# A change to a kernel

A Trainium2 kernel in raw Bass. Each change is traced through the code before it is run; then its result is given, and at the end why.

## The inputs

From the reference program:

~~~python
D_MODEL = 1024
BATCH = 1
SEQ = 256
DEPTH = 2
N_MIXERS = 3
NORM_EPS = 1e-6
ROPE_THETA = 500000.0
NEG_INF = -1e30
POS_OFFSET_MAX = 4096
DILATED_PAIRS = ((128, 1), (512, 4), (2048, 16))
A_GROUPS = len(DILATED_PAIRS)
A_HEAD_DIM = 128
A_HEADS = D_MODEL // A_HEAD_DIM
ROT_DIM = A_HEAD_DIM // 4
B_HEAD_DIM = 64
B_HEADS = D_MODEL // B_HEAD_DIM
B_DECAY_LORA = 64
B_ICLR_LORA = 64
B_GATE_LORA = 128
B_N_MU = 8
B_DECAY_SCALE = math.exp(-0.5)
B_GN_EPS = 64e-5
C_HEADS = D_MODEL // 64
C_Q_LORA = 384
C_KV_LORA = 128
C_NOPE = 64
C_ROPE = ROT_DIM
C_V = 64
Q_BLOCK = 128
D_FF = 2816
N_EXPERTS = 8
TOP_K = 2
D_FF_EXPERT = 3584
kernel_name = "hybrid_dilated_rwkv7_mla_moe_encoder"
~~~

The reference program's inputs, by name, type and shape:

~~~text
x: float32 [1, 256, 1024]
positions: int32 [1, 256]
ln_mix: float32 [2, 1024]
ln_ffn: float32 [2, 1024]
a_wqkv: float32 [1, 1024, 9216]
a_qk_norm: float32 [1, 2, 3, 128]
a_wo: float32 [1, 1024, 1024]
b_mu: float32 [1, 8, 1024]
b_wrkv: float32 [1, 3, 1024, 1024]
b_w0: float32 [1, 2, 1024]
b_w1: float32 [1, 2, 1024, 64]
b_w2: float32 [1, 2, 64, 1024]
b_a0: float32 [1, 2, 1024]
b_a1: float32 [1, 2, 1024, 64]
b_a2: float32 [1, 2, 64, 1024]
b_g1: float32 [1, 1024, 128]
b_g2: float32 [1, 128, 1024]
b_kk: float32 [1, 1024]
b_ka: float32 [1, 1024]
b_rk: float32 [1, 1024]
b_lnx: float32 [1, 2, 1024]
b_wo: float32 [1, 1024, 1024]
c_wa: float32 [0, 1024, 544]
c_qa_norm: float32 [0, 384]
c_kva_norm: float32 [0, 128]
c_wq_b: float32 [0, 384, 1536]
c_wkv_b: float32 [0, 128, 2048]
c_qk_norm: float32 [0, 2, 96]
c_wo: float32 [0, 1024, 1024]
f_w13: float32 [1, 1024, 5632]
f_w2: float32 [1, 2816, 1024]
m_router: float32 [1, 1024, 8]
m_w13: float32 [1, 8, 1024, 7168]
m_w2: float32 [1, 8, 3584, 1024]
~~~

## The kernel

This version passes the check below. Parts that the changes do not touch are left out, as marked.

~~~python
import collections
import math
from contextlib import ExitStack
import numpy as np
import concourse.bass as bass
from concourse import mybir
F32 = mybir.dt.float32
I32 = mybir.dt.int32
ALU = mybir.AluOpType
ACT = mybir.ActivationFunctionType
AX = mybir.AxisListType.X
P = 128
D = 1024
S = 256
# ... lines 15 to 25 left out
RH = 64
RQ = 256
NQ = D // RQ
RHD = D // RH
COLS = (slice(0, RH), slice(RH, P))
QUADS = tuple(slice(32 * a, 32 * a + 32) for a in range(4))
LORA = 64
GN_EPS = 64e-5
DECAY = math.exp(-0.5)
BLK = 16
SLOT = 4096
WORDS = 57040
UPS = 3 * (FFE // 512)
R = 6
RQ_SLOTS = 4
# ... lines 41 to 43 left out
U_QKV = 18
U_AWO = 2
U_FF = 17
FF_UPS = FF // 256
# ... lines 48 to 52 left out
U_EXPERT = 21
GE = FFE // 256
# ... lines 55 to 72 left out
C_ROOM = C_RANK + EXPERTS
C_FORCE = C_ROOM + 2 * EXPERTS
C_ALL = C_FORCE + EXPERTS
U16, UOFF, L16, LOFF, UI, US, LI, LS = range(8)
def constants():
# ... lines 78 to 99 left out
    first, last = (i < P // 2)[:, None].astype(np.float32), (i >= P // 2)[:, None].astype(np.float32)
# ... lines 101 to 109 left out
    def link(self, ins):
        self.n += 1
        ins.then_inc(self.sem, 1)
        self.eng.wait_ge(self.sem, self.n)
# ... lines 114 to 121 left out
def build(nc, x_in, xp_in, pos_in, const_in, mask_in, vec_in, rows_in, qk_rows, qk_cols, wqkv, awo, wrkv, w0, w1, w2, a0, a1, a2,
          g1, g2, bwo, fw13, fw2, router, mw13, mw2, out):
    ctx = ExitStack()
    with ctx:
        arena = ctx.enter_context(nc.sbuf_tensor("arena", [P, WORDS], F32))
        ps = ctx.enter_context(nc.psum_tensor("ps", [P, 8, 512], F32))
# ... lines 128 to 132 left out
            def take(self, *shape, parts=P):
                n = math.prod(shape)
                v = arena[0:parts, self.at:self.at + n]
                self.at += n
                assert self.at <= self.end, (self.at, self.end)
                if len(shape) > 1:
                    names = "abcd"[:len(shape)]
                    v = v.rearrange(f"p ({' '.join(names)}) -> p {' '.join(names)}",
                                    **{n: s for n, s in zip(names, shape)})
                return v
# ... lines 143 to 213 left out
        assert m.at <= WORDS - 3 * SLOT
        m = Region(WORDS - 3 * SLOT, WORDS)
        dense_slot, late_slot, tenth = (m.take(SLOT) for _ in range(3))
        LATE_AT = m.at - 2 * SLOT
# ... lines 218 to 221 left out
        loraT = [m.take(S, parts=LORA + 1) for _ in range(4)]
        sgT = m.take(S)
        after_pre = m.at
# ... lines 225 to 238 left out
        ff_room = [[m.take(SLOT // 4) for _ in range(3)] for _ in range(2)]
        ff_sums = [[w.rearrange("p (k n) -> p k n", n=256) for w in room] for room in ff_room]
# ... lines 241 to 246 left out
        def hid_block(j, t, i):
            n, h = 4 * j, down_blocks(j)
            rows, n = (hidF[0], n) if n < 16 else (hidF[1], n - 16)
            return rows[:, n + h * i:n + h * i + h, t * P:(t + 1) * P]
        def features(n):
            return rkv[:, n].rearrange("p t (u s) -> p (t u) s", s=S)
        MIXES = ((0, d_c, mx[:, 0]), (4, d_f, mx[:, 1]), (6, d_f, d_f), (5, d_b, features(1)), (7, d_b, d_b), (3, d_c, features(2)),
                 (1, d_c, mx[:, 1]), (2, d_c, mx[:, 0]))
        m = Region(after_pre, after_pre + 4 * KB * S)
# ... lines 256 to 271 stand in the diff
        b_ = [b0, m.take(T, RQ)]
        keb = [keb0, [m.take(2, RQ) for _ in range(2)]]
        y_sum = m.take(T, RQ)
        gate = m.take(T, RQ)
        par_g, rowsB = [], []
        for _ in range(2):
            par_g.append(m.take(RQ))
            rowsB.append(m.take(2, RQ))
        m = Region(after_pads + 6 * KB * S, after_pads + 6 * KB * S + 5 * KB * LORA + KB * LORA)
        assert m.at <= LATE_AT
# ... lines 282 to 287 stand in the diff
        dirs = []
        for d in range(2):
            o = {}
            o["E"] = lent12.take(T, 2, RQ)
            for n in ("inv", "kt", "kd", "a", "sig"):
                o[n] = lent12.take(T, RQ)
            dirs.append(o)
        ar_early = [lent12.take(2, 2, P) for _ in range(2)]
        lent = Region(3 * SLOT, 5 * SLOT)
        ar_first = [lent.take(2, 2, P) for _ in range(2)]
        mo_first = [lent.take(4, P) for _ in range(2)]
        bk = [lent.take(2, 2, P) for _ in range(4)]
        mo_early = [lent.take(4, P) for _ in range(2)]
        mo_late = [mo_first, [lent.take(4, P) for _ in range(2)]]
        Xs = lent.take(16, P)
        lent = Region(5 * SLOT, R * SLOT)
        ar_late = [ar_first, [lent.take(2, 2, P) for _ in range(2)]]
        gm1 = [lent.take(4, P) for _ in range(4)]
        ze = [[lent.take(4, RH) for _ in range(2)] for _ in range(2)]
# ... lines 307 to 313 stand in the diff
        moT = features(1)
        SETS = ((0, 0), (0, 1), (1, 1), (1, 0))
        def lanes_of(i):
            d, t = SETS[i]
            return (d * 2 + t) * 4
        def ar_of(q, i):
            return ar_late[q % 2][i // 2] if i % 2 else ar_early[i // 2]
# ... lines 321 to 345 left out
        head_done = sem("head_done")
# ... lines 347 to 349 left out
        in_rowB = [sem("in_rowB0"), sem("in_rowB1")]
        class Pair:
            def __init__(self, name):
# ... lines 353 to 358 stand in the diff
        ET, E, E2T, z1, z2, z3, z4, z5 = (Pair(n) for n in ("ET", "E", "E2T", "z1", "z2", "z3", "z4", "z5"))
        St, KS, Y = Pair("St"), Pair("KS"), Pair("Y")
        cum_ps, end_ps = sem("cum_ps"), sem("end_ps")
        mo_ok = sem("mo_ok")
        xd_out, lane_in, inv_ok, td_out, gt_in = (sem(n) for n in ("xd_out", "lane_in", "inv_ok", "td_out", "gt_in"))
# ... lines 364 to 375 left out
        def copy_of(n, name):
            if name == "first":
# ... lines 378 to 393 left out
        def ff_copy(i, name):
            if name == "first":
# ... lines 396 to 401 left out
        def down_sum(j, name):
            first = FF_S0 + 4 * FF_UPS + 8 * j
# ... lines 404 to 471 left out
        def _(sp):
# ... lines 473 to 487 left out
            def wait_free(u):
                if u < U_QKV:
                    back = u - RQ_SLOTS
                elif u < U_QKV + R:
                    last = [v for v in range(U_QKV) if v % RQ_SLOTS == u % R]
                    back = last[-1] if last else U_QKV - 1
                else:
                    back = u - R
# ... lines 496 to 528 left out
            def lora_params(q):
                c = q * RQ
                for j, (wj, w_bias) in enumerate(((w2[0], w0[0]), (w2[1], w0[1]), (a2[0], a0[0]), (a2[1], a0[1]))):
                    sp.dma_start(par_l[0:LORA, j], wj[:, c:c + RQ]).then_inc(in_par, 16)
                    sp.dma_start(par_l[LORA:LORA + 1, j], w_bias[c:c + RQ].unsqueeze(0)).then_inc(in_par, 16)
# ... lines 534 to 541 left out
            def expert_unit(u, e):
                kind, g, _ = plans[(u - MOE0) // U_EXPERT][(u - MOE0) % U_EXPERT]
# ... lines 544 to 553 left out
            def diagonal_blocks(q):
                sp.wait_ge(X.sb, 4 * (q + 1))
# ... lines 556 to 563 left out
                for half, dst in ((slice(0, RH), lin), (slice(RH, P), lin_x)):
                    sp.dma_start(dst[half].rearrange("p i k -> p (i k)"), xd.rearrange("m b i k -> (m b) (i k)")[half]).then_inc(lane_in, 16)
# ... lines 566 to 568 left out
                sp.dma_start(td.rearrange("m b i k -> (m b) (i k)"), inv_t.rearrange("p i k -> p (i k)")).then_inc(td_out, 16)
                sp.wait_ge(td_out, 16 * (q + 1))
# ... lines 571 to 587 left out
            for q in range(NQ - 1):
# ... lines 589 to 594 left out
                if q + 2 < NQ:
                    sp.wait_ge(head_done, q + 2)
                    gate_params(q + 2)
            sp.wait_ge(gm.ps, 4 * NQ)
# ... lines 599 to 604 left out
            def first_free(u):
# ... lines 606 to 608 left out
                elif slot in (5, 0, 6):
                    sp.wait_ge(Y.ps, NQ)
                elif slot == 8:
                    sp.wait_ge(head_done, NQ + 1)
# ... lines 613 to 617 left out
            for u in range(MOE0, MOE_END):
                n, at = (u - MOE0) // U_EXPERT, (u - MOE0) % U_EXPERT
# ... lines 620 to 648 left out
        def _(pe):
            mm = pe.matmul
            def run(o, pairs, **kw):
                for n, (a, b) in enumerate(pairs):
                    last = mm(o, a, b, start=(n == 0), stop=(n == len(pairs) - 1))
                return last
            def by_halves(o, pairs):
                for n, (a, b) in enumerate(pairs):
                    for c in COLS:
                        last = mm(o[c], a[:, c], b, start=(n == 0), stop=(n == len(pairs) - 1))
                return last
# ... lines 660 to 719 left out
            def ff_up(i):
# ... lines 721 to 726 left out
                pe.wait_ge(copied, ff_copy(i, "first"))
# ... lines 728 to 787 left out
            for hg in range(HG):
# ... lines 789 to 825 left out
                def product_s2(n):
                    pe.wait_ge(copied, copy_of(n, "first"))
# ... lines 828 to 890 left out
                def scores(j):
                    h, t, c = j // 2, j % 2, hg * 8 + j
                    bank = 3 + c % 2
# ... lines 894 to 898 left out
                    run(ps[:, bank, S + P:512], [(qT[:, 2, h, q], kT[:, 2, h, q])]).then_inc(sc_ps, 1)
# ... lines 900 to 945 left out
            for bank in range(2):
                pe.wait_ge(mix_ready, (2 * bank + 3) * KB)
# ... lines 948 to 954 left out
            run(ps[:, 2, 0:S], [(lg1[:, k, :], MIXES[5][2][:, k, :]) for k in range(KB)]).then_inc(mix_ps, 1)
            def project(c):
# ... lines 957 to 961 left out
                run(ps[:, 6 + c % 2, :], [(MIXES[5 + j][2][:, k, t * P:(t + 1) * P], w[:, k, :]) for k in range(KB)]).then_inc(rkv_ps, 1)
# ... lines 963 to 965 left out
            def value(q, t, h):
                return rkv[:, 2, t, q * RQ + h * RH:q * RQ + (h + 1) * RH]
            def decay_sums(q, d):
                if d == 0:
                    pe.wait_ge(in_par, 128 * (q + 1))
                    if q:
                        pe.wait_ge(br.sb, 4 * q)
                        pe.wait_ge(gm.sb, 8 * q)
                for n in range(2):
                    for t in range(T):
                        last = run(ps[:, 2 * d + n, t * RQ:(t + 1) * RQ], [(loraT[2 * n + d][:, t * P:(t + 1) * P], par_l[:, 2 * n + d, :])])
                last.then_inc(za.ps, 1)
            def cumulated(q, d):
                pe.wait_ge(za.sb, q * 4 + 2 * d + 2)
                cen = [const[:, C_CEN + (2 * d + n) * P:C_CEN + (2 * d + n + 1) * P] for n in range(2)]
                for t in range(T):
                    for n in range(2):
                        last = run(ps[:, 2 * d + t, n * RQ:(n + 1) * RQ], [(cen[n], dirs[d]["sig"][:, t, :])])
                last.then_inc(cum_ps, 1)
            def ends(q, d):
                sig = dirs[d]["sig"]
                pe.wait_ge(ex_ok[d], q * 6 + 2)
                run(ps[:, 2 * d, 0:RQ], [(tri(LS if d == 0 else US), sig[:, d, :])])
                for pr in range(2):
                    last = run(ps[:, 2 * d, RQ + pr:RQ + pr + 1], [(sig[:, 1 - d, pr * P:(pr + 1) * P], const[:, C_HALF + d:C_HALF + d + 1])])
                last.then_inc(end_ps, 1)
            def operands(q, i):
                d, t = SETS[i]
# ... lines 994 to 997 left out
                else:
                    pe.wait_ge(X.sb, at_set(q, i - 2))
                for done, bank, first, second in ((tA, b, o["E"][:, t, 1], o["E"][:, t, 0]), (tB, b + 1, o["inv"][:, t], o["kt"][:, t])):
                    for pr in range(2):
                        c = slice(pr * P, (pr + 1) * P)
                        pe.transpose(ps[:, bank, (2 * pr) * P:(2 * pr + 1) * P], first[:, c], ident)
                        last = pe.transpose(ps[:, bank, (2 * pr + 1) * P:(2 * pr + 2) * P], second[:, c], ident)
                    last.then_inc(done.ps, 1)
            def system(q, i):
                d, t = SETS[i]
                b, ar = 2 * (i % 2), ar_of(q, i)
                pe.wait_ge(tA.sb, at_set(q, i))
                pe.wait_ge(tB.sb, at_set(q, i))
                for h in range(4):
                    r, pr = slice(h % 2 * RH, h % 2 * RH + RH), h // 2
# ... lines 1013 to 1032 stand in the diff
                at = t * RQ + h * RH
                for c in COLS:
                    ins = mm(ps[c, 4, at:at + RH], lhsT[:, c], rhs, start=first, stop=last, skip_group_check=True)
                return ins
            def values(q, i):
# ... lines 1038 to 1061 stand in the diff
                def four(done, of, by, width=P, rows=slice(0, P)):
                    bank = 5 + turn[0] % 3
                    turn[0] += 1
                    for h in range(4):
                        o = ps[rows, bank, h * width:(h + 1) * width]
                        product = by_halves if width == RH and rows == slice(0, P) else run
                        last = product(o, [(of[:, h, rows], by[:, h, :])])
# ... lines 1069 to 1073 left out
            def head_turn(q):
                nq = q + 1 if q + 1 < NQ else None
                four, _ = chain_of(q, 0)
# ... lines 1077 to 1083 left out
                pe.wait_ge(br.sb, 4 * (q + 1))
                pe.wait_ge(gm.sb, 8 * (q + 1))
# ... lines 1086 to 1088 left out
                pe.wait_ge(z0.sb, 4 * (q + 1))
# ... lines 1090 to 1122 left out
                def early_y():
                    for d in range(2):
                        need(z5, 0, d)
                        for h in range(4):
                            add_y(d, h, gm1[2 * d][:, h, :], ze[d][0][:, h, :])
                def state():
                    bank = 5 + 16 % 3
                    for d in range(2):
                        pe.wait_ge(ke_ok[d], 2 * (q + 1))
                        k = keb[q % 2][d]
                        for h in range(4):
                            r, c = slice(h % 2 * RH, h % 2 * RH + RH), slice(h * RH, (h + 1) * RH)
                            at = (2 * d + h // 2) * RH
                            last = run(ps[r, bank, at:at + RH], [(k[:, 0, c], value(q, d, h)), (k[:, 1, c], ze[d][0][:, h, :])])
                    last.then_inc(St.ps, 1)
                def keys_by_state(n, d):
                    for h in range(4):
                        last = by_halves(ps[:, 5 + n % 3, h * RH:(h + 1) * RH], [(ar_late[q % 2][d][:, h // 2, 0, :], S0[d][:, h, :])])
                    last.then_inc(KS.ps, 1)
                def state_y(d):
                    for h in range(4):
                        add_y(1 - d, h, ar_late[q % 2][d][:, h // 2, 1, :], S0[d][:, h, :])
# ... lines 1145 to 1164 left out
                need(ET, 1, 0)
                keys_by_state(20, 1)
                turn[0] += 2
                need(E, 1, 0)
# ... lines 1169 to 1174 stand in the diff
                four(z1, gt_of(1, 1), z0l[1], RH)
                need(E, 1, 1)
# ... lines 1177 to 1182 stand in the diff
                four(z2, ETm[1], zl[1][0], RH)
                need(E2T, 1, 1)
                bank = 5 + turn[0] % 3
                turn[0] += 1
                pe.wait_ge(in_rowB[q % 2], 32 * (q // 2 + 1))
                for t in range(T):
                    last = run(ps[:, bank, t * RQ:(t + 1) * RQ], [(sgT[:, t * P:(t + 1) * P], par_g[q % 2])])
# ... lines 1190 to 1201 left out
                    four(z5, E2Tm[d], zl[d][1], RH, late_rows[d])
                for d in range(2):
                    need(z5, 1, d)
                    for h in range(4):
# ... lines 1206 to 1212 stand in the diff
            cumulated(0, 0)
            cumulated(0, 1)
            project(6)
# ... lines 1216 to 1225 left out
            system(0, 2)
            system(0, 3)
            project(9)
# ... lines 1229 to 1235 stand in the diff
            def mix_transposes(b):
                for f in range(2):
                    for t in range(T):
# ... lines 1239 to 1244 left out
            for b in range(4):
                if b in (0, 3):
                    pe.wait_ge(head_done, NQ + b // 3)
# ... lines 1248 to 1272 left out
            run(ps[:, 5, 0:EXPERTS], [(tri(US), chosen[:, 0, :])])
            run(ps[:, 5, EXPERTS:2 * EXPERTS], [(tri(US), chosen[:, 1, :]), (ones, chosen[:, 0, :])]).then_inc(place_ps, 1)
            run(ps[:, 6, 0:EXPERTS], [(ones, chosen[:, 0, :]), (ones, chosen[:, 1, :])]).then_inc(place_ps, 1)
# ... lines 1276 to 1280 left out
            def gather_half(b, half, width, back=None):
                if half and back is not None:
                    pe.wait_ge(pickT_sb, back)
# ... lines 1284 to 1287 left out
            def scatter(results, b, back, width):
                pe.wait_ge(y_sb, results)
                pe.wait_ge(pickT_sb, back)
                for k in range(4):
                    t, h = k // 2, k % 2
                    run(ps[:, (4, 7, 0, 1)[k], :], [(pickT[0:width, b, t, :], yb[0:width, h * 512:(h + 1) * 512])]).then_inc(back_ps, 1)
            def expert(n, runs, results, light, c, b, plan, landed, before_last=None, between=None):
# ... lines 1295 to 1308 left out
                for kind, g, u in plan:
# ... lines 1310 to 1338 left out
                    else:
                        w = unit(u).rearrange("p (k n) -> p k n", n=D)
                        first, end = g == 0, g == GE // 2 - 1
# ... lines 1342 to 1344 left out
                        if light:
                            down_halves(g, w, first, end).then_inc(down_ps, 1)
                        elif end:
                            down_halves(g, w, first, end)
                            down_quarters(g, w, first, end).then_inc(down_ps, 1)
                        else:
                            down_quarters(g, w, first, end)
                            down_halves(g, w, first, end).then_inc(down_ps, 1)
# ... lines 1353 to 1363 left out
            def side_work(n, p):
                if p and not IS_LIGHT[n]:
                    pe.wait_ge(hide_sb, RUNS0[n] + 3 * (p - 1) + 3)
                if p in (0, 1, 2, 5) and n:
# ... lines 1368 to 1378 left out
                    run(ps[:, (4, 7)[p % 2], :], [(pickT[0:ROOM[e], e % 2, t, :], yb[0:ROOM[e], h * 512:(h + 1) * 512])]).then_inc(back_ps, 1)
# ... lines 1380 to 1403 left out
            for k, bank in enumerate((4, 7, 0, 1)):
                t, h = k // 2, k % 2
                mm(ps[:, bank, :], pickT[0:ROOM[-1], 1, t, :], yb[0:ROOM[-1], h * 512:(h + 1) * 512], start=False, stop=True).then_inc(back_ps, 1)
# ... lines 1407 to 1420 left out
        def _(act):
# ... lines 1422 to 1448 left out
            for hg in range(HG):
# ... lines 1450 to 1468 left out
                def copy_first(n):
# ... lines 1470 to 1472 left out
                    act.activation(first_sum, ps[:, n % 2, 0:256], ACT.Copy, scale=x_scale(0)).then_inc(copied, 1)
                def copy_mid(n):
                    act.wait_ge(proj_ready, product(n, "S2"))
                    act.activation(mid_sum, ps[:, n % 2, 0:256], ACT.Copy, scale=x_scale(1)).then_inc(copied, 1)
                def copy_late(n):
                    act.wait_ge(proj_ready, product(n, "S1"))
                    act.activation(late_sum, ps[:, n % 2, 0:256], ACT.Copy, scale=x_scale(1)).then_inc(copied, 1)
                def copy_out(n):
                    act.wait_ge(proj_ready, product(n, "S4"))
                    act.activation(tile_half(n, 0, 1), ps[:, n % 2, 0:256], ACT.Copy, scale=x_scale(0)).then_inc(copied, 1)
# ... lines 1483 to 1486 left out
                for n in range(hg * 10, hg * 9 + 9):
                    if n == 0:
                        for t in range(T):
                            act.wait_ge(proj_ready, t + 1)
                            act.wait_ge(rms_rt, t + 1)
                            act.activation(qn[:, 0, t].rearrange("p h d -> p (h d)"), ps[:, 2 * t, :], ACT.Copy, scale=x_scale(t)).then_inc(copied, 1)
# ... lines 1493 to 1521 left out
                for j in range(8):
# ... lines 1523 to 1526 left out
                    act.activation(pT[:, c % 2].rearrange("p a b -> p (a b)"), ps[:, 2, :], ACT.Copy).then_inc(pT_sb, 1)
# ... lines 1528 to 1539 left out
            def ff_copied(dst, bank, count):
                act.wait_ge(proj_ready, count)
                act.activation(dst, ps[:, bank, 0:256], ACT.Copy).then_inc(copied, 1)
# ... lines 1543 to 1546 left out
            def ff_turned_in(i):
                act.wait_ge(turned_ps, i + 1)
                act.activation(hid_rows(i).rearrange("p f s -> p (f s)"), ps[:, 2 + i % 2, :], ACT.Copy).then_inc(turned_in, 1)
# ... lines 1550 to 1569 left out
            act.activation(down_first, ps[:, DOWN_BANK["P1"], :], ACT.Copy).then_inc(copied, 1)
# ... lines 1571 to 1584 left out
            def project_out(c):
                act.wait_ge(rkv_ps, c + 1)
                bank = 4 + c if c < 4 else 6 + c % 2
                act.activation(rkv[:, c // 4, c % 2, (c // 2 % 2) * 512:(c // 2 % 2 + 1) * 512], ps[:, bank, :], ACT.Copy).then_inc(rkv_sb, 1)
            for c in range(4):
                project_out(c)
            for j in range(5):
                act.wait_ge(mix_ps, j + 1)
                rows = COLS[j % 2] if j < 4 else slice(0, P)
                dst = loraT[(0, 2, 1, 3)[j]][0:LORA, :] if j < 4 else sgT
                f = (ACT.Tanh, ACT.Copy, ACT.Tanh, ACT.Copy, ACT.Sigmoid)[j]
                act.activation(dst, ps[rows, j // 2, 0:S], f).then_inc(mix_sb, 1)
# ... lines 1597 to 1605 left out
            def powers(q, d):
                o = dirs[d]
                act.wait_ge(cum_ps, 2 * q + d + 1)
                for t in range(T):
                    act.activation(o["E"][:, t].rearrange("p a n -> p (a n)"), ps[:, 2 * d + t, :], ACT.Exp, scale=-DECAY).then_inc(ex_ok[d], 1)
                    act.activation(o["inv"][:, t, :], ps[:, 2 * d + t, 0:RQ], ACT.Exp, scale=DECAY).then_inc(ex_ok[d], 1)
# ... lines 1612 to 1615 left out
            def operands_out(q, i):
                b = 2 * (i % 2)
                act.wait_ge(tA.ps, at_set(q, i))
                act.activation(ar_of(q, i).rearrange("p a b c -> p (a b c)"), ps[:, b, :], ACT.Copy).then_inc(tA.sb, 1)
                act.wait_ge(tB.ps, at_set(q, i))
                act.activation(bk[i].rearrange("p a b c -> p (a b c)"), ps[:, b + 1, :], ACT.Copy).then_inc(tB.sb, 1)
            def system_out(q, i):
                b, m0 = 2 * (i % 2), lanes_of(i)
                act.wait_ge(X.ps, at_set(q, i))
                if q and i == 0:
                    act.wait_ge(xd_out, 128 * q)
                act.activation(Xs[:, m0:m0 + 4, :].rearrange("p (a f) n -> p a f n", f=2),
                               ps[:, b:b + 2, 0:S].rearrange("p f (a n) -> p a f n", a=2), ACT.Copy).then_inc(X.sb, 1)
# ... lines 1629 to 1635 stand in the diff
                at = [0]
                def out_of(s, late, d, dst, width=P):
                    bank = 5 + at[0] % 3
                    at[0] += 1
                    if s:
                        act.wait_ge(s.ps, chain(q, late, d))
                        act.activation(dst.rearrange("p a b -> p (a b)"), ps[:, bank, 0:4 * width], ACT.Copy).then_inc(s.sb, 1)
# ... lines 1643 to 1658 left out
                at[0] = 12
# ... lines 1660 to 1670 left out
                at[0] = 17
                out_of(ET, 1, 0, ETm[0])
                out_of(E, 1, 0, Em[0])
                at[0] = 21
# ... lines 1675 to 1679 left out
                    out_of(E2T, 1, d, E2Tm[d])
                act.wait_ge(gate_ps, q + 1)
                act.wait_ge(head_done, q + 1)
                act.activation(gate.rearrange("p t n -> p (t n)"), ps[:, 5 + 29 % 3, :], ACT.Copy).then_inc(gate_sb, 1)
# ... lines 1684 to 1691 stand in the diff
            project_out(5)
            powers(0, 0)
            powers(0, 1)
            project_out(6)
# ... lines 1696 to 1702 left out
            project_out(8)
            for i in (2, 3):
                operands_out(0, i)
            for i in (2, 3):
# ... lines 1707 to 1713 stand in the diff
            for b in range(4):
                if b == 2:
                    act.wait_ge(head_done, NQ + 1)
                    act.dma_start(rw, router.rearrange("(k p) n -> p k n", p=P)).then_inc(in_router, 16)
                act.wait_ge(oT_ps, 5 + b)
                act.activation(moT[:, 2 * b:2 * b + 2, :].rearrange("p a s -> p (a s)"), ps[:, b, :], ACT.Copy).then_inc(oT_sb, 1)
            rms_squares(3, d_b.rearrange("p k s -> p (k s)")[:, 0:D], (x_done, 6, 8))
            for t in range(T):
                act.wait_ge(rms_rt, 6 + t + 1)
                act.activation(xn[:, t, :], x[:, t, :], ACT.Copy, scale=stat[:, 14 + t:15 + t]).then_inc(rms_xn, 1)
            act.wait_ge(lg_soft, 1)
            act.activation(logits.rearrange("p a b -> p (a b)"), logits.rearrange("p a b -> p (a b)"), ACT.Exp).then_inc(lg_soft, 1)
            def pickT_out(c, b):
                act.wait_ge(pickT_ps, c)
                act.activation(pickT[:, b].rearrange("p t n -> p (t n)"), ps[:, 4, 0:S], ACT.Copy).then_inc(pickT_sb, 1)
            def expert(n, runs, light, before_last=None):
                per = 2 if light else 3
                for j in range(per * (GE // 2)):
                    p = j // per
                    bank = (2 * p % 4, (2 * p + 1) % 4, (7, 4)[p % 2])[j % per]
# ... lines 1734 to 1736 left out
                    act.activation(sg_e[RH:P, j % 2, :], ps[0:RH, bank, 0:256], ACT.Silu).then_inc(sge_sb, 1)
# ... lines 1738 to 1741 left out
                for a, r in enumerate(COLS):
                    last = act.activation(yb[0:RH, a * 512:(a + 1) * 512], ps[r, 5, :], ACT.Copy)
# ... lines 1744 to 1746 left out
            for t in range(T):
                for h in range(2):
                    act.wait_ge(back_ps, RETURNED - 4 + 2 * t + h + 1)
                    act.activation(x[:, t, h * 512:(h + 1) * 512], ps[:, ((4, 7), (0, 1))[t][h], :], ACT.Copy).then_inc(back_sb, 1)
# ... lines 1751 to 1759 left out
        def _(dve):
# ... lines 1761 to 1844 left out
            def scaled_tile(n, t):
                if n % 3 < 2:
# ... lines 1847 to 1849 left out
                    dve.tensor_tensor(qn[:, n % 3, t], qn[:, n % 3, t],
                                      stat[:, b + 4:b + 8].unsqueeze(2).broadcast_to([P, 4, HEAD]), ALU.mult).then_inc(proj_taken, 1)
# ... lines 1852 to 1854 left out
            first, second = (tokens_of(0, i) for i in range(2))
            link(dve.tensor_tensor(tok_sums[0], tokens_of(1, 0), tokens_of(1, 1), ALU.add))
            link(dve.tensor_tensor(tok_sums[1], tok_sums[0], first, ALU.subtract))
            dve.tensor_tensor(tok_sums[2], first, tokens_of(1, 0), ALU.subtract).then_inc(sums_ok, 1)
# ... lines 1859 to 2106 left out
            def scaled_b(q, d):
                o = dirs[d]
                dve.tensor_tensor(o["kt"], o["kd"], o["inv"], ALU.mult).then_inc(ops_ok[d], 1)
                dve.tensor_tensor(o["inv"], o["a"], o["inv"], ALU.mult).then_inc(ops_ok[d], 1)
# ... lines 2111 to 2115 left out
            def over_pairs(mask):
                return tri(mask).unsqueeze(1).unsqueeze(1).broadcast_to([P, 2, 2, P])
            def by_pair(a):
                return a.rearrange("p (a f) n -> p a f n", f=2)
            def off_blocks(q, i):
                d, m0 = SETS[i][0], lanes_of(i)
                dve.wait_ge(X.sb, at_set(q, i))
# ... lines 2123 to 2145 stand in the diff
                dve.tensor_copy(inv_t[0:RH], inv_l[0:RH].rearrange("p i k -> p k i")).then_inc(inv_ok, 1)
                dve.tensor_copy(inv_t[RH:P], inv_l[RH:P]).then_inc(inv_ok, 1)
            def head_turn(q):
                nq = q + 1 if q + 1 < NQ else None
                def bank(n):
                    return ps[:, 5 + n % 3, :]
                def step(s, n, late, d, dst, src):
                    dve.wait_ge(s.ps, chain(q, late, d))
                    dve.tensor_tensor(dst.rearrange("p a b -> p (a b)"), bank(n)[:, 0:RQ], src.rearrange("p a b -> p (a b)"), ALU.add).then_inc(s.sb, 1)
# ... lines 2155 to 2159 left out
                def chain_step(s, n, late):
                    for d in range(2):
# ... lines 2162 to 2165 left out
                        elif s is z3:
# ... lines 2167 to 2187 left out
                for d in range(2):
                    for f in range(2):
                        r = slice(f * RH, f * RH + RH)
                        dve.tensor_tensor(S0[d][r, f::2, :], ps[r, 5 + 16 % 3, 2 * d * RH:2 * (d + 1) * RH].rearrange("p (a n) -> p a n", a=2),
                                          pm[q % 2][d][r].unsqueeze(2).broadcast_to([RH, 2, RH]), ALU.mult).then_inc(St.sb, 1)
# ... lines 2193 to 2195 left out
                dve.wait_ge(z0.sb, 4 * (q + 1))
                for d in range(2):
                    z = z0l[d].rearrange("p a b -> p (a b)")
                    dve.wait_ge(KS.ps, 2 * q + d + 1)
                    dve.tensor_tensor(z, bank(19 + d)[:, 0:RQ], z, ALU.add).then_inc(KS.sb, 1)
# ... lines 2201 to 2224 stand in the diff
            key_steps(0, 0)
            scaled_a(0, 0)
            scaled_b(0, 0)
# ... lines 2228 to 2230 left out
            off_blocks(0, 0)
            off_blocks(0, 1)
            to_end(0, 0)
# ... lines 2234 to 2242 stand in the diff
            q, y = NQ - 1, y_sum
            last_row = [row_of(rowsB[q % 2], n) for n in range(2)]
            def heads(a):
# ... lines 2246 to 2248 left out
            def spread(n):
                return per_head(n).unsqueeze(3).broadcast_to([P, T, 4, RH])
            dve.wait_ge(head_done, NQ)
            dve.wait_ge(sum_ok, NQ + 1)
            dve.wait_ge(Y.sb, NQ)
            dve.wait_ge(in_rowB[q % 2], 32 * (q // 2 + 1))
            link(dve.tensor_reduce(per_head(16), heads(y), AX, ALU.add))
# ... lines 2256 to 2258 left out
            link(dve.tensor_reduce(per_head(24), heads(w_), AX, ALU.add))
# ... lines 2260 to 2266 left out
            dve.tensor_tensor(mixo[:, :, q * RQ:(q + 1) * RQ], y, gate, ALU.mult).then_inc(head_done, 1)
# ... lines 2268 to 2322 left out
            dve.tensor_tensor(logits, logits, top.unsqueeze(2).broadcast_to([P, T, EXPERTS]), ALU.subtract).then_inc(lg_soft, 1)
# ... lines 2324 to 2333 left out
            def turns():
                E = EXPERTS
# ... lines 2336 to 2352 left out
            def overflow_list():
# ... lines 2354 to 2356 left out
                for h in range(2):
                    over = full_e[:, 0, h * E:(h + 1) * E]
                    room = const[:, C_ROOM + h * E:C_ROOM + (h + 1) * E]
# ... lines 2360 to 2412 left out
            def expert(n, runs, light, side=None):
                per = 2 if light else 3
                for p in range(GE // 2):
                    for i in range(per):
                        j = per * p + i
                        bank = (2 * p % 4, (2 * p + 1) % 4, (7, 4)[p % 2])[i]
                        dve.wait_ge(sge_sb, runs + (j + 1))
                        dve.tensor_tensor(hid_e[RH:P, p % 2, i, :], sg_e[RH:P, j % 2, :], ps[RH:P, bank, 0:256], ALU.mult).then_inc(hide_sb, 1)
# ... lines 2421 to 2469 left out
        def _(pool):
            n_step = 0
            def link(ins):
                nonlocal n_step
                n_step += 1
                ins.then_inc(pool_step, 1)
                pool.wait_ge(pool_step, n_step)
# ... lines 2477 to 2519 left out
            pool.memset(flat[:, 0::BLK + 1], 1.0).then_inc(pad_ok, 1)
# ... lines 2521 to 2536 left out
            pool.memset(small, 0.0).then_inc(head_done, 1)
# ... lines 2538 to 2565 left out
            def group_norm(q):
                y, row, qs = y_sum, rowsB[q % 2], slice(q * RQ, (q + 1) * RQ)
                pool.wait_ge(in_rowB[q % 2], 32 * (q // 2 + 1))
                pool.wait_ge(Y.sb, q + 1)
# ... lines 2570 to 2582 left out
                pool.tensor_tensor(mixo[:, :, qs], y, gate, ALU.mult).then_inc(head_done, 1)
                pool.wait_ge(head_done, q + 2)
# ... lines 2585 to 2594 left out
            pool.wait_ge(head_done, NQ + 1)
# ... lines 2596 to 2627 left out
~~~

## The check

Each version is built for the chip and then run in the instruction-level simulator with its race detector on. The run must end, and the outputs must be finite and agree with the reference within bounds. A version can fail by a data race, a semaphore race, a deadlock, NaN or inf, wrong values, a read of memory that it has not written, or a refusal by the build. The simulator fills memory that was never written with NaN and refuses most reads of bytes that still belong to an earlier tile.

## Change 1, to the kernel above

~~~diff
--- before.py
+++ after.py
@@ -256,16 +256,19 @@
         rowsA = [m.take(3, RQ) for _ in range(2)]
         GT = m.take(16, P)
         S0 = [m.take(4, RH) for _ in range(2)]
-        inv_l = m.take(BLK, BLK)
+        inv_room = m.take(BLK * BLK + BLK)
+        inv_l = inv_room[:, 0:BLK * BLK].rearrange("p (i k) -> p i k", k=BLK)
         small = m.take(64)
         half_power = m.take(8)
         pm = [[m.take(2) for _ in range(2)] for _ in range(2)]
         kkn = m.take(T, RQ)
         w_ = m.take(T, RQ)
-        lin = m.take(BLK, BLK)
+        lin_room = m.take(BLK * BLK + BLK)
+        lin = lin_room[:, 0:BLK * BLK].rearrange("p (i k) -> p i k", k=BLK)
         lin_x = m.take(BLK, BLK)
-        prod = m.take(BLK * BLK)
-        inv_t = m.take(BLK, BLK)
+        prod = m.take(2 * BLK * BLK)
+        inv_t = prod[:, BLK * BLK:].rearrange("p (i k) -> p i k", k=BLK)
+        cross = m.take(BLK // 2, BLK // 2)
         keb0 = [m.take(2, RQ) for _ in range(2)]
         b0 = m.take(T, RQ)
         m = Region(after_pads + 4 * KB * S, after_pads + 6 * KB * S)
@@ -282,6 +285,7 @@
         E2Tm = [m.take(4, P) for _ in range(2)]
         z0e = [m.take(4, RH) for _ in range(2)]
         z0l = [m.take(4, RH) for _ in range(2)]
+        gm23_two = [m.take(4, P) for _ in range(2)]
         m = Region(after_pads + 6 * KB * S + 6 * KB * LORA, WORDS - SLOT)
         par_l = m.take(4, RQ, parts=LORA + 1)
         lent12 = Region(SLOT, 3 * SLOT)
@@ -307,7 +311,9 @@
         lent = Region(0, SLOT)
         zl = [[lent.take(4, RH) for _ in range(2)] for _ in range(2)]
         lent = Region(0, SLOT)
-        gm23 = [[lent.take(4, P) for _ in range(2)] for _ in range(2)]
+        gm23_one = [lent.take(4, P) for _ in range(2)]
+        gm23_zero = [lent.take(4, P) for _ in range(2)]
+        gm23 = [gm23_zero, gm23_one, gm23_two, gm23_zero]
         Em = [lent.take(4, P) for _ in range(2)]
         ETm = [lent.take(4, P) for _ in range(2)]
         mixo = rkv[:, 0]
@@ -353,6 +359,9 @@
                 self.ps, self.sb = sem(name + "_ps"), sem(name + "_sb")
         def chain(q, late, d):
             return q * 4 + late * 2 + d + 1
+        PAIR_AT = (0, 2, 1, 3)
+        def at_pair(q, i):
+            return q * 4 + PAIR_AT[i] + 1
         def at_set(q, i):
             return q * 4 + i + 1
         za, tA, tB, X, br, gm, z0 = (Pair(n) for n in ("za", "tA", "tB", "X", "br", "gm", "z0"))
@@ -1013,20 +1022,23 @@
                     last = run(ps[:, b + h % 2, pr * P:(pr + 1) * P], [(ar[r, pr, 0, :], bk[i][r, pr, 0, :])])
                 last.then_inc(X.ps, 1)
             def pairings(q, i):
-                ar = ar_of(q, i)
-                if i:
-                    pe.wait_ge(br.sb, at_set(q, i - 1))
+                ar, n = ar_of(q, i), PAIR_AT[i]
+                bank = 5 if n == 2 else 2
+                if n == 0:
+                    pe.wait_ge(X.sb, 4 * (q + 1))
+                else:
+                    pe.wait_ge(br.sb, q * 4 + n)
                 for pr in range(2):
                     for f in range(2):
                         r = slice(f * RH, f * RH + RH)
                         last = run(ps[:, f, pr * P:(pr + 1) * P], [(bk[i][r, pr, 0, :], ar[r, pr, 1, :])])
                 last.then_inc(br.ps, 1)
-                if i >= 2:
-                    pe.wait_ge(gm.sb, q * 8 + 2 * (i - 1))
+                if n % 2:
+                    pe.wait_ge(gm.sb, q * 8 + 2 * n - (n == 3) * 2)
                 for pr in range(2):
                     for f in range(2):
                         r = slice(f * RH, f * RH + RH)
-                        last = run(ps[:, (2, 5)[i % 2] + f, pr * S:(pr + 1) * S],
+                        last = run(ps[:, bank + f, pr * S:(pr + 1) * S],
                                    [(bk[i][r, pr, 1, :], ar[r, pr].rearrange("p a n -> p (a n)"))])
                 last.then_inc(gm.ps, 1)
             def add_y(t, h, lhsT, rhs, first=False, last=False):
@@ -1038,24 +1050,21 @@
                 d, t = SETS[i]
                 if i == 0 and q:
                     pe.wait_ge(Y.sb, q)
-                pe.wait_ge(gm.sb, q * 8 + 2 * i + 2)
+                pe.wait_ge(gm.sb, 2 * at_pair(q, i))
                 if i:
-                    pe.wait_ge(z0.sb, at_set(q, i - 1))
+                    pe.wait_ge(z0.sb, at_pair(q, i) - 1)
                 for h in range(4):
                     c = h * RH
-                    last = by_halves(ps[:, 7, c:c + RH], [(gm23[i % 2][0][:, h, :], value(q, t, h))])
+                    last = by_halves(ps[:, 7, c:c + RH], [(gm23[i][0][:, h, :], value(q, t, h))])
                 last.then_inc(z0.ps, 1)
                 for h in range(4):
-                    add_y(t, h, gm23[i % 2][1][:, h, :], value(q, t, h), first=(i == 0 and h == 0))
-            def all_pairings(q):
-                pe.wait_ge(X.sb, 4 * (q + 1))
-                pairings(q, 0)
+                    add_y(t, h, gm23[i][1][:, h, :], value(q, t, h), first=(i == 0 and h == 0))
+            def later_pairings(q):
                 pairings(q, 1)
                 values(q, 0)
-                pairings(q, 2)
+                values(q, 2)
+                pairings(q, 3)
                 values(q, 1)
-                pairings(q, 3)
-                values(q, 2)
                 values(q, 3)
             def chain_of(q, late):
                 turn = [17 * late]
@@ -1169,6 +1178,8 @@
                 four(ET, mo[1], gt_of(1, 1))
                 pe.wait_ge(KS.sb, 2 * q + 1)
                 four(E, gt_of(1, 1), mo[1])
+                if nq:
+                    pairings(nq, 0)
                 pe.wait_ge(KS.sb, 2 * q + 2)
                 four(z1, gt_of(0, 1), z0l[0], RH)
                 need(ET, 1, 1)
@@ -1177,6 +1188,8 @@
                 four(E2T, Em[0], ETm[0])
                 need(z1, 1, 0)
                 four(E2T, Em[1], ETm[1])
+                if nq:
+                    pairings(nq, 2)
                 need(z1, 1, 1)
                 four(z2, ETm[0], zl[0][0], RH)
                 need(E2T, 1, 0)
@@ -1206,7 +1219,7 @@
                         last = add_y(1 - d, h, gm1[2 * d + 1][:, h, :], zl[d][0][:, h, :], last=True)
                 last.then_inc(Y.ps, 1)
                 if nq:
-                    all_pairings(nq)
+                    later_pairings(nq)
             decay_sums(0, 0)
             decay_sums(0, 1)
             project(5)
@@ -1229,7 +1242,9 @@
             project(10)
             project(11)
             pe.wait_ge(rkv_sb, 12)
-            all_pairings(0)
+            pairings(0, 0)
+            pairings(0, 2)
+            later_pairings(0)
             for q in range(NQ):
                 head_turn(q)
             pe.wait_ge(Y.sb, NQ)
@@ -1629,7 +1644,7 @@
             def values_out(q, i):
                 d, t = SETS[i]
                 src = ps[:, 7, 0:RQ].rearrange("p (h n) -> p h n", h=4)
-                act.wait_ge(z0.ps, at_set(q, i))
+                act.wait_ge(z0.ps, at_pair(q, i))
                 act.activation(z0l[d] if i % 2 else z0e[d], src, ACT.Copy).then_inc(z0.sb, 1)
             def head_turn(q):
                 nq = q + 1 if q + 1 < NQ else None
@@ -1684,8 +1699,10 @@
                 at[0] = 32
                 for d in range(2):
                     out_of(z4, 1, d, zl[d][1], RH)
+                act.wait_ge(Y.ps, q + 1)
+                act.activation(y_sum.rearrange("p t n -> p (t n)"), ps[:, 4, :], ACT.Copy).then_inc(Y.sb, 1)
                 if nq:
-                    for i in range(4):
+                    for i in (0, 2, 1, 3):
                         values_out(nq, i)
             gates_out(0, 0)
             gates_out(0, 1)
@@ -1707,7 +1724,7 @@
                 system_out(0, i)
             for c in (9, 10, 11):
                 project_out(c)
-            for i in range(4):
+            for i in (0, 2, 1, 3):
                 values_out(0, i)
             for q in range(NQ):
                 head_turn(q)
@@ -2123,23 +2140,39 @@
                 dve.tensor_tensor(mo_of(q, i), Xs[:, m0:m0 + 4, :], tri((LOFF, UOFF)[d]).unsqueeze(1).broadcast_to([P, 4, P]),
                                   ALU.mult).then_inc(mo_ok, 1)
             def pairings_out(q, i):
-                d, b = SETS[i][0], (2, 5)[i % 2]
+                d, n = SETS[i][0], PAIR_AT[i]
+                b = 5 if n == 2 else 2
                 kar = ps[:, b:b + 2, :].rearrange("p f (a s n) -> p a f s n", a=2, s=2)
                 back = ps[:, 0:2, 0:S].rearrange("p f (a n) -> p a f n", a=2)
-                dve.wait_ge(br.ps, at_set(q, i))
+                dve.wait_ge(br.ps, at_pair(q, i))
                 dve.tensor_tensor(by_pair(gm1[i]), back, over_pairs((UI, LI)[d]), ALU.mult).then_inc(br.sb, 1)
-                dve.wait_ge(gm.ps, at_set(q, i))
-                dve.tensor_tensor(by_pair(gm23[i % 2][0]), kar[:, :, :, 0, :], over_pairs((US, LS)[d]), ALU.mult).then_inc(gm.sb, 1)
-                dve.tensor_tensor(by_pair(gm23[i % 2][1]), kar[:, :, :, 1, :], over_pairs((UI, LI)[d]), ALU.mult).then_inc(gm.sb, 1)
+                dve.wait_ge(gm.ps, at_pair(q, i))
+                dve.tensor_tensor(by_pair(gm23[i][0]), kar[:, :, :, 0, :], over_pairs((US, LS)[d]), ALU.mult).then_inc(gm.sb, 1)
+                dve.tensor_tensor(by_pair(gm23[i][1]), kar[:, :, :, 1, :], over_pairs((UI, LI)[d]), ALU.mult).then_inc(gm.sb, 1)
+            HB = BLK // 2
+            def corners(room):
+                return room.rearrange("p (b r) -> p b r", r=HB * BLK + HB)[:, :, 0:HB * BLK].rearrange("p b (i k) -> p b i k", k=BLK)[:, :, :, 0:HB]
             def inverse_rows(q, lo, hi):
                 if lo == 1:
                     dve.wait_ge(lane_in, 32 * (q + 1))
+                    if q:
+                        dve.wait_ge(td_out, 16 * q)
                     link(dve.tensor_copy(lin[RH:P], lin_x[RH:P].rearrange("p i k -> p k i")))
+                inv, rows = corners(inv_room), corners(lin_room)
                 for i in range(lo, hi):
-                    p = prod[:, 0:i * i].rearrange("p (k j) -> p k j", j=i)
-                    link(dve.tensor_tensor(p, inv_l[:, 0:i, 0:i].rearrange("p j k -> p k j"),
-                                           lin[:, i, 0:i].unsqueeze(1).broadcast_to([P, i, i]), ALU.mult))
-                    link(dve.tensor_reduce(inv_l[:, i, 0:i], p, AX, ALU.add))
+                    p = prod[:, 0:2 * i * i].rearrange("p (b k j) -> p b k j", b=2, j=i)
+                    link(dve.tensor_tensor(p, inv[:, :, 0:i, 0:i].rearrange("p b j k -> p b k j"),
+                                           rows[:, :, i, 0:i].unsqueeze(2).broadcast_to([P, 2, i, i]), ALU.mult))
+                    link(dve.tensor_reduce(inv[:, :, i, 0:i], p, AX, ALU.add))
+            def times(dst, a, b):
+                p = prod.rearrange("p (i k j) -> p i k j", i=HB, k=HB)
+                link(dve.tensor_tensor(p, b.rearrange("p j k -> p k j").unsqueeze(1).broadcast_to([P, HB, HB, HB]),
+                                       a.unsqueeze(2).broadcast_to([P, HB, HB, HB]), ALU.mult))
+                link(dve.tensor_reduce(dst, p, AX, ALU.add))
+            def inverse_low():
+                times(cross, lin[:, HB:BLK, 0:HB], inv_l[:, 0:HB, 0:HB])
+            def inverse_cross():
+                times(inv_l[:, HB:BLK, 0:HB], inv_l[:, HB:BLK, HB:BLK], cross)
             def inverse_out(q):
                 if q:
                     dve.wait_ge(td_out, 16 * q)
@@ -2201,24 +2234,20 @@
                 if nq:
                     off_blocks(nq, 2)
                     off_blocks(nq, 3)
+                    pairings_out(nq, 0)
+                    pairings_out(nq, 2)
                 chain_step(z2, 27, 1)
                 if nq:
-                    inverse_rows(nq, 1, 3)
+                    inverse_rows(nq, 1, 4)
                 chain_step(z3, 30, 1)
                 if nq:
-                    inverse_rows(nq, 3, 8)
+                    inverse_rows(nq, 4, HB)
+                    inverse_low()
                 chain_step(z5, 34, 1)
                 if nq:
-                    inverse_rows(nq, 8, 13)
-                dve.wait_ge(Y.ps, q + 1)
-                dve.wait_ge(head_done, q + 1)
-                dve.tensor_copy(y_sum.rearrange("p t n -> p (t n)"), ps[:, 4, :]).then_inc(Y.sb, 1)
-                if nq:
-                    pairings_out(nq, 0)
+                    inverse_cross()
+                    inverse_out(nq)
                     pairings_out(nq, 1)
-                    inverse_rows(nq, 13, BLK)
-                    inverse_out(nq)
-                    pairings_out(nq, 2)
                     pairings_out(nq, 3)
             key_rates(0, 0)
             key_rates(0, 1)
@@ -2234,9 +2263,11 @@
             to_end(0, 1)
             off_blocks(0, 2)
             off_blocks(0, 3)
-            inverse_rows(0, 1, BLK)
+            inverse_rows(0, 1, HB)
+            inverse_low()
+            inverse_cross()
             inverse_out(0)
-            for i in range(4):
+            for i in (0, 2, 1, 3):
                 pairings_out(0, i)
             for q in range(NQ):
                 head_turn(q)
~~~

### Trace

1. Hunks in order.
- Memory: `inv_l` and `lin` become views of 272-word rooms, `prod` grows to 512 words with `inv_t` as its upper half, and `cross` (64 words) is new.
- `gm23_two` follows `z0l`.
- Slot 0 is renamed: `gm23 = [gm23_zero, gm23_one, gm23_two, gm23_zero]`.
- `PAIR_AT = (0, 2, 1, 3)` and `at_pair` are new.
- PE `pairings`: new order and banks (gm 2-3, except n=2 in 5-6; br stays in 0-1).
- `values` waits by `at_pair`; `later_pairings` replaces `all_pairings`.
- `pairings(nq, 0)` and `pairings(nq, 2)` move into the late chain.
- ACT: `values_out` order is 0, 2, 1, 3, and ACT takes over the `y_sum` copy.
- DVE: `pairings_out` follows suit, and the inverse becomes two 8x8 corners plus two products.

2. Space in the first region. `Region(after_pre, after_pre + 4*KB*S)` holds 8192 words, with KB = 8. The running sum is:
- rowsA 1536, GT 3584, S0 4096, inv_room 4368, small 4432, half_power 4440, pm 4448
- kkn 4960, w_ 5472, lin_room 5744, lin_x 6000, prod 6512, cross 6576, keb0 7600, b0 8112

80 words (320 bytes a partition) remain, so `take`'s assertion holds.

3. Space for `gm23_two`. The region is 5·512 + 512 = 3072 words. E2Tm takes 1024, z0e 512, z0l 512 and gm23_two 1024, which is 3072 exactly. `par_l` begins at that same end, so the two do not overlap. Weight slots that may share these bytes late are loaded under partly unprinted waits; E2Tm beside it is used later than gm23_two, in the last turn.

4. Are the corner views right? r = 8·16+8 = 136, and 2·136 = 272. Block 1 starts at word 136 = row 8, column 8. Its last element is 136+112+7 = 255. The 16 spare words are never touched. For i=1 the product is [P,2,1,1]; for i=7 it is [P,2,7,7] = 98 words. Three free dims per operand match `over_pairs`' [P,2,2,P].

5. Is the algebra the same? The old recurrence is inv[i] = Σ lin[i,j]·inv[j], so inv = (I−L)⁻¹. Its lower-left block is inv22·L21·inv11. `inverse_low` puts L21·inv11 in `cross`; `inverse_cross` multiplies by inv22. In `times`, p[i,k,j] = b[j,k]·a[i,j], reduced over j. That is the matrix product. Upper entries of inv_l are read as zero and the diagonal as one, as the old loop also needed; the `flat` memset gives the ones, and the zero fill is not printed. Every step is linked, so same-engine read-after-write is held by a semaphore wait, which the Trainium skill's VectorE page asks for.

6. `times` writes all 512 words of `prod`, including `inv_t`, which SP sends to `td`. Can it hit the earlier send? `inverse_rows` with lo == 1 gains `dve.wait_ge(td_out, 16 * q)`. For nq=1 that is 16, the full count of turn 0's store. In the same turn `inverse_out` writes inv_t only after the linked reduce. That closes it.

7. PSUM banks of the pairings, q=0.
- n=0 (i=0): waits X.sb 4, writes 0-1, then 2-3.
- n=1 (i=2): br.sb ≥ 1, then gm.sb ≥ 2, so 2-3 have been read.
- n=2 (i=1): br.sb ≥ 2, then banks 5-6 with no gm wait.
- n=3 (i=3): br.sb ≥ 3, gm.sb ≥ 6−2 = 4, so n=1's reads of 2-3 are done.

Are 5-6 free for n=2? In a turn, it comes after `need(z5, 1, d)` for both d; z4's bank 5 was copied before z5 for d = 1 could start, and z5 at turns 34, 35 uses 6 and 7. At q=0, `rkv_sb` 12 precedes it.

8. Is `pairings(nq, 0)` too early for banks 0-3? It waits X.sb 4(nq+1), so all four systems have left those banks. The issue point of `system(nq, 3)` is not printed. However, ACT's printed tail after E2T has no `system_out`, so ACT runs it before E2T's copies, and PE must issue it before `need(E2T, 1, 0)`. The printed PE lines from ET(1,1) onward contain no system, so it lies earlier.

9. Deadlock around the move. PE passes n=0 once ACT's system_out is done; ACT's possible predecessors there are ET and E copies, whose products PE already issued. DVE reaches `pairings_out(nq, 0)` after z1 for both d, and PE issues both z1 before E2T. PE's n=1 needs br.sb and gm.sb from that same DVE call, and comes before `need(z1, 1, 1)`. DVE's `pairings_out(nq, 2)` then gets both of its ps counts. z2 follows. No cycle forms.

10. Aliasing in slot 0. gm23_one is words 0-1023, the same as `zl` (4·256). gm23_zero is 1024-2047, clear of zl, Em and ETm. Early writes go only to gm23[0] = zero and gm23[2] = two. gm23_one is written for n=2, whose br.ps comes after the turn's last zl read, since PE matmuls complete in program order (the Trainium skill's TensorE page). gm23[3] reuses zero: `values(q, 0)` is issued before `pairings(q, 3)`, and DVE waits that pairing's gm.ps. That also closes.

11. `gm1[0]` and `gm1[2]` are now overwritten during turn q. Their readers are `early_y`'s `gm1[2 * d]`; the late sum reads only gm1[1] and gm1[3]. Where `early_y` is called is not printed. If it precedes the late E products, br.ps orders it. `ar_late` alternates by q%2, and the pairings' ar_early holds nq's operands already.

12. `values`: order 0, 2, 1, 3 waits gm.sb 2, 4, 6, 8 and z0.sb 1, 2, 3 between. ACT's copies run in that order, so bank 7 is always drained. The first `add_y` is still i=0, h=0, so bank 4's bits are cleared once on each half. Destinations z0e and z0l still go by i%2 and d.

13. `y_sum` on ACT. The removed DVE wait `head_done, q + 1` exists on ACT before the gate copy, ahead of the new one. Thus pool's `group_norm(q-1)` has finished with y_sum. Y.sb has one writer, ACT. `values(nq, 0)` waits Y.sb nq before writing bank 4 again, and the final DVE code waits Y.sb NQ. ACT waits on Y.ps only after copying z4, which PE needs for z5; no cycle.

14. Weighing. No printed line gives a race, wrong number, cycle or space refusal. The riskiest new access is the early write of gm1[0], gm1[2], gm23_zero and gm23_two amid the late chain, closed by `dve.wait_ge(br.ps, at_pair(q, i))` behind in-order PE work, with the unprinted `early_y` call as the remaining doubt. The `prod`/`inv_t` overlap is closed by the added td_out wait. The forecast is that the version passes.

Verdict before the run: it passes the check (chance of passing: 82 in 100).

### Result

The version passed the check. It also gave the right result on a Trainium2 chip.

## Why change 1 passed

A near version failed with a data race:

~~~text
PsumBankConflict: PSUM bank conflict (core 0): DVE READ(ps) and the earlier PE WRITE(ps) both use PSUM bank 0, partitions 0-31, and nothing orders them: the earlier instruction is PE instruction #1494 and engine DVE is only synchronized with PE instructions through #1487.
Prior Instruction I-3644 :  PE Matmult out=[dt.float32@ps_set+384:[[4096, 128], [1, 128]]] in=[dt.float32@arena_set+12160:[[57040, 64], [1, 128]], dt.float32@arena_set+15616:[[57040, 64], [1, 128]]] start_tensor_calc=True stop_tensor_calc=True tile_size=(64, 128) tile_position=(0, 0) 
[cut]
~~~

From that version to this one:

~~~diff
--- before.py
+++ after.py
@@ -1024,13 +1024,13 @@
             def pairings(q, i):
                 ar, n = ar_of(q, i), PAIR_AT[i]
-                bank, back = 5 if n == 2 else 2, n % 2 * S
+                bank = 5 if n == 2 else 2
                 if n == 0:
                     pe.wait_ge(X.sb, 4 * (q + 1))
-                elif n >= 2:
-                    pe.wait_ge(br.sb, q * 4 + n - 1)
+                else:
+                    pe.wait_ge(br.sb, q * 4 + n)
                 for pr in range(2):
                     for f in range(2):
                         r = slice(f * RH, f * RH + RH)
-                        last = run(ps[:, f, back + pr * P:back + (pr + 1) * P], [(bk[i][r, pr, 0, :], ar[r, pr, 1, :])])
+                        last = run(ps[:, f, pr * P:(pr + 1) * P], [(bk[i][r, pr, 0, :], ar[r, pr, 1, :])])
                 last.then_inc(br.ps, 1)
                 if n % 2:
@@ -2142,7 +2142,7 @@
             def pairings_out(q, i):
                 d, n = SETS[i][0], PAIR_AT[i]
-                b, at = 5 if n == 2 else 2, n % 2 * S
+                b = 5 if n == 2 else 2
                 kar = ps[:, b:b + 2, :].rearrange("p f (a s n) -> p a f s n", a=2, s=2)
-                back = ps[:, 0:2, at:at + S].rearrange("p f (a n) -> p a f n", a=2)
+                back = ps[:, 0:2, 0:S].rearrange("p f (a n) -> p a f n", a=2)
                 dve.wait_ge(br.ps, at_pair(q, i))
                 dve.tensor_tensor(by_pair(gm1[i]), back, over_pairs((UI, LI)[d]), ALU.mult).then_inc(br.sb, 1)
~~~

The easiest break is PSUM banks 0 and 1, through which all four pairings of a head group pass. Without a wait, PE would write one pairing there while DVE may still be reading the previous one in `pairings_out`. In this version every pairing after the first waits `pe.wait_ge(br.sb, q * 4 + n)`. DVE raises `br.sb` with its read of `back`, in the same order 0, 2, 1, 3, so n = 1, 2, 3 wait for 1, 2, 3 reads at q = 0.

The near version put odd n at columns 256 to 511 of the same banks and gave n = 1 no wait on `br.sb`. Its message shows a PE write at `ps_set+384`: bank 0, column S + P, so odd n, f = 0, pr = 1. The operands agree: 12160 is `ar_early[1]` (11776) plus 384, and 15616 is `bk[2]` (15360) plus 256, hence i = 2 and n = 1. The DVE read is likely that of `pairings_out(q, 0)`; the message does not name the instruction.

Disjoint columns do not help. The Trainium skill's PSUM page gives the rule: a different address in the same bank and quadrant still collides. The message applies it to bank 0, partitions 0-31.

The trace in hindsight. The forecast was right. Step 7 decided it: it recounts "br.sb ≥ 1", 2 and 3, the waits the near version lacked or loosened. It draws its conclusion only for banks 2-3 and 5-6, never saying that these waits free banks 0-1, and step 14 ranks the `gm1` and `gm23` writes above that reuse. One statement in step 9 is false: DVE does not reach `pairings_out(nq, 0)` after z1. Its printed lines go from the adds that raise `KS.sb` straight to `off_blocks` and `pairings_out`, and PE issues both late z1 products only after `pe.wait_ge(KS.sb, 2 * q + 2)`, behind `pairings(nq, 0)`. That `pairings_out` needs nothing of z1, so the slip adds no cycle. Step 2's KB = 8 is not printed. Steps 3, 8 and 11 rested partly on left-out lines (late weight loads, the place of `system`, the call of `early_y`); so did step 9, since the line that raises `z1.sb` is left out. The simulator pass ends those doubts for the simulator; the right result on the chip is separate evidence.

To carry over. When a change reorders or moves PE writes that share a PSUM bank with another engine's reads, check that each write waits for the previous read of that bank and quadrant. Separate columns of the bank are no protection.
